# A change to a kernel

A Trainium2 kernel in raw Bass. Each change is traced through the code before it is run; then its result is given, and at the end why.

## The inputs

From the reference program:

~~~python
D_MODEL = 1024
BATCH = 1
SEQ = 256
DEPTH = 2
N_EVEN = (DEPTH + 1) // 2
N_ODD = DEPTH // 2
EPS = 1e-6
CONF_WIDTH = D_MODEL // 2
CONF_KERNEL = 31
LRU_WIDTH = D_MODEL // 2
LRU_HEADS = 8
LRU_HEAD_DIM = LRU_WIDTH // LRU_HEADS
LRU_CONV = 4
LRU_C = 8.0
AB_IN = 2 * CONF_WIDTH + 2 * LRU_WIDTH
AB_OUT = CONF_WIDTH + LRU_WIDTH
ML_HEADS = 8
ML_V_DIM = D_MODEL
ML_HEAD_V = ML_V_DIM // ML_HEADS
ML_HEAD_QK = ML_HEAD_V // 2
ML_QK_DIM = ML_HEADS * ML_HEAD_QK
ML_CHUNK = 64
ML_IN = 2 * ML_QK_DIM + 2 * ML_V_DIM + 2 * ML_HEADS
D_FF = int(math.ceil(8 * D_MODEL / 3 / 256)) * 256
GRID_W = 64
CTX_LEN = 256
N_Q_HEADS = 8
N_KV_HEADS = 2
GQA_GROUP = N_Q_HEADS // N_KV_HEADS
HEAD_DIM = 64
WINDOW = 128
ATT_BLOCK = 128
ROPE_BASE = 10000.0
Q_DIM = N_Q_HEADS * HEAD_DIM
KV_DIM = N_KV_HEADS * HEAD_DIM
SG_GROUPS = 8
SG_HEAD = 64
SG_WIDTH = SG_GROUPS * SG_HEAD
SG_CHUNK = 128
EVEN_IN = Q_DIM + 2 * KV_DIM + 2 * SG_WIDTH
EVEN_MIX = Q_DIM + SG_WIDTH
CONV_WIDTH = D_MODEL
def setup_inputs(seed=0):
    out = dict(first_inputs(seed))
    for name, value in second_inputs(seed + 1).items():
        if name != "x":
            out[name + "_2"] = value
    return out
def setup_inputs(seed=0):
    import zlib
    import numpy as np
    out = dict(_drawn_inputs(seed))
    spreads = {}
    factors = {'lru_b_a': 8.0,
     'lru_b_x': 8.0,
     'ctx_2': 6.314,
     'c_ctx_2': 2.826,
     'b_ada_2': 2.928,
     'g_norm2_2': 3.016,
     'attn_sink_2': 8.0,
     'g_sgu_2': 6.092,
     'b_spatial_2': 6.629,
     'b_router_group_2': 8.0,
     'b_router_expert_2': 8.0}
    for name, (base, spread) in spreads.items():
        noise = np.random.default_rng([zlib.crc32(name.encode()), seed]).standard_normal(out[name].shape)
        drawn = base * np.exp(spread * noise) if base else spread * noise
        out[name] = __import__('jax').numpy.asarray(drawn.astype(out[name].dtype))
    for name, factor in factors.items():
        out[name] = (out[name] * factor).astype(out[name].dtype)
    return out
~~~

## The kernel

This version passes the check below. Parts that the changes do not touch are left out, as marked.

~~~python
from contextlib import ExitStack
import concourse.bass as bass
from concourse import mybir
F32 = mybir.dt.float32
ALU = mybir.AluOpType
ACT = mybir.ActivationFunctionType
AX = mybir.AxisListType.X
P = 128
D = 1024
KT = D // P
T = 256
TT = T // P
DFF = 2816
FT = DFF // P
CH = 512
RING = 6
SLOT = KT * CH
EPS = 1e-6
WORK = 12080
HALF = 512
HTL = HALF // P
# ... lines 22 to 25 left out
HEADS = 8
# ... lines 27 to 31 left out
CAP = 64
PAIR = 2 * CAP
# ... lines 34 to 62 left out
        self.engine, self.given, self.taken = engine, {}, {}
    def give(self, instruction, sem):
        instruction.then_inc(sem, 1)
        self.given[sem] = self.given.get(sem, 0) + 1
    def take(self, sem, n=1):
        self.taken[sem] = self.taken.get(sem, 0) + n
        self.engine.wait_ge(sem, self.taken[sem])
# ... lines 70 to 72 left out
def build(nc, a, out):
    with ExitStack() as ctx:
        def sb(name, shape):
            return ctx.enter_context(nc.sbuf_tensor(name, shape, F32))
        def sem(name):
            return ctx.enter_context(nc.semaphore(name))
        ring = sb("ring", [P, RING, SLOT])
        x = sb("x", [P, KT, T])
        h = sb("h", [P, KT, T])
        sq = sb("sq", [P, KT, T])
        work = sb("work", [P, WORK])
        vec = sb("vec", [P, NVEC])
        con = sb("con", [P, NCON])
        misc = sb("misc", [33, NROW])
        ones = sb("ones", [P, P])
        zeros = sb("zeros", [P, T])
        bd = sb("bd", [P, 2, HTL, P])
        gw = sb("gw", [P, KT, 16])
        rw = sb("rw", [P, 2, KT, NLOG])
        wsp = sb("wsp", [P, HEADS, P])
        bsp = sb("bsp", [HEADS, P])
        sgu_g = sb("sgu_g", [P, HALF])
        sink = sb("sink", [P, 8])
        silu_c = sb("silu_c", [P, KT, 2])
        ada = sb("ada", [P, 2, 48, 2])
        scale_g = sb("scale_g", [P, 5, KT])
        rstd = sb("rstd", [P, T])
        root = sb("root", [P, T])
        root_c = sb("root_c", [P, T])
        eps = sb("eps", [P, 1])
# ... lines 103 to 108 stand in the diff
            return vec[:, VEC[name][0]:VEC[name][0] + VEC[name][1]]
        def cst(name, n=P):
            return con[0:n, CON[name][0]:CON[name][0] + CON[name][1]]
        def rowv(name):
            return misc[32:33, ROW[name][0]:ROW[name][0] + ROW[name][1]]
        def region(at, *shape, n=P):
            size = 1
            for s in shape:
                size *= s
            assert at + size <= WORK
            w = work[0:n, at:at + size]
            if len(shape) == 2:
                return w.rearrange("p (a b) -> p a b", a=shape[0])
            return w
# ... lines 123 to 125 left out
        tri = cst("tri")
        window = cst("window").rearrange("p (a b) -> p a b", a=TT)
        sel8 = misc[0:8, 0:8 * P].rearrange("p (a b) -> p a b", a=8)
        selb = misc[0:8, 8 * P:SELS].rearrange("p (a b) -> p a b", a=4)
        ones_row = ones[32:33, :]
# ... lines 131 to 139 left out
        ymix = region(9348, KT, T)
        taps = sq[:].rearrange("p a b -> p (a b)").rearrange("p (a b) -> p a b", a=TAPS)
        ff = region(0, FT, T)
        made = region(FT * T + 4 * T, 2, 2 * 512).rearrange("p a (w c) -> p a w c", w=2)
        sgt = region(FT * T, 2, T)
        fft = region(FT * T + 2 * T, 2, T)
        q_m = region(0, HTL, T)
        k_m = region(1024, HTL, T)
# ... lines 148 to 160 stand in the diff
        u_a = region(1024, HTL, T)
        z_a = region(2048, TT, HALF)
        zc = region(3072, TT, HALF)
        kd = region(4096, 2, 2 * T)
# ... lines 165 to 202 left out
        tiles_act = sem("tiles_for_act")
        tiles_dve = sem("tiles_for_dve")
        memsets = sem("memsets_done")
        vchain = sem("vector_step_done")
        achain = sem("scalar_step_done")
        down_part = sem("down_part_done")
        out_stored = sem("out_stored")
# ... lines 210 to 217 stand in the diff
        S = {n: sem(n) for n in names}
        layer_names = ("diag row_full row_copied gate_full gate_sig gate_freed up_full up_freed hid_ready "
                       "down_done masks_ready weights_turned spread_ready gathered xg_ready gated half_done hid_turned hg_ready yt_ready scattered").split()
        E = [{n: sem(f"expert_{n}_{l}") for n in layer_names} for l in range(2)]
        chunks = []
        def chunk(src, nk=KT, cols=CH):
            chunks.append((src, nk, cols))
# ... lines 225 to 229 left out
        def ffn_chunks(l):
            for c in range(6):
                n = min(CH, DFF - c * CH)
                chunk(a["w_ff_gate"][l, c, :, :, 0:n], cols=n)
                chunk(a["w_ff_up"][l, c, :, :, 0:n], cols=n)
                for i in range(2):
                    ada_chunks.append(len(chunks))
                    chunk(a["w_ada"][l, 2 * c + i])
            for c in range(2):
                for k0 in range(0, FT, KT):
# ... lines 240 to 246 stand in the diff
        ffn_chunks(1)
        chunk(a["w_even_kv"], cols=256)
        for c in range(3):
            chunk(a["w_even"][c])
# ... lines 251 to 259 left out
        moe_first.append(len(chunks))
# ... lines 261 to 265 left out
        bank_of = {tiles_act: [], tiles_dve: []}
# ... lines 267 to 270 left out
        def _(pe):
# ... lines 272 to 277 left out
            def open_bank(b):
                if owner[b] is not None:
                    pe.wait_ge(*owner[b])
            def close_bank(b, last, full, free, reads=1):
                turn.give(last, full)
                bank_of[full].append(b)
                freed[free] = freed.get(free, 0) + reads
                owner[b] = (free, freed[free])
            def next_bank():
                state["bank"] = (state["bank"] + 1) % 4
                open_bank(state["bank"])
                return state["bank"]
            def stat_bank():
                state["stat"] ^= 1
                open_bank(4 + state["stat"])
                return 4 + state["stat"]
            def next_chunk():
                n = state["chunk"]
                state["chunk"] += 1
                pe.wait_ge(slot_loaded[n % RING], 16 * (n // RING + 1))
                _, nk, cols = chunks[n]
                return n, ring[:, n % RING, 0:nk * cols].rearrange("p (k c) -> p k c", k=nk)
            def release(n, full):
                released[n] = (full, turn.given[full])
            def product(w, m, rhs, full, free, ready=None, nready=KT):
                b = next_bank()
                nk = rhs.shape[1]
                for k in range(nk):
                    if ready is not None and k < nready:
                        turn.take(ready)
                    last = mm(ps[:, b, 0:T], w[:, k, m * P:(m + 1) * P], rhs[:, k, :],
                              start=(k == 0), stop=(k == nk - 1))
                close_bank(b, last, full, free)
                return b
            def dense(rhs, full, free, ready=None, nready=KT):
                n, w = next_chunk()
                for m in range(w.shape[2] // P):
                    product(w, m, rhs, full, free, ready, nready)
                    ready = None
                release(n, full)
            def stats(n=KT):
                b = stat_bank()
                for k in range(n):
                    turn.take(S["squares"])
                    last = mm(ps[:, b, 0:T], ones[:], sq[:, k, :], start=(k == 0), stop=(k == n - 1))
                close_bank(b, last, tiles_act, S["roots"])
            def ada_sums(l, c):
                for w in range(conditions(l, c)):
                    turn.take(S["ada_made"])
                    b = stat_bank()
                    for m in range(4):
                        last = mm(ps[:, b, 2 * m:2 * m + 2], made[:, c % 2, w, m * P:(m + 1) * P], ones[:, 0:2],
# ... lines 330 to 336 stand in the diff
            b = stat_bank()
            close_bank(b, mm(ps[:, b, 0:8], ones_row, rowv("sink"), start=True, stop=True),
                       tiles_act, S["rows_spread"])
            stats()
            dense(h, tiles_act, S["glu_gate"], S["h_ready"])
            dense(h, tiles_dve, S["glu"])
            dense(h, tiles_act, S["rec_in"])
            dense(h, tiles_act, S["gelu_in"])
            pe.wait_ge(blocks_loaded, 64)
            for j in range(HTL):
                turn.take(S["lru_conv"])
                for g in range(2):
                    b = next_bank()
                    close_bank(b, mm(ps[:, b, 0:T], bd[:, g, j, :], xr[:, j, :], start=True, stop=True),
                               tiles_act, S["lru_gate"])
            turn.take(S["glu"], HTL)
            for n in range(PE_CONV * CK):
                j, k = HTL - PE_CONV + n // CK, n % CK
                if k == 0:
                    b = next_bank()
                turn.take(S["tap_ready"])
                last = mm(ps[:, b, 0:T], taps[:, n % TAPS, :], cpad[:, j, k:k + T], start=(k == 0), stop=(k == CK - 1))
                if k == CK - 1:
                    close_bank(b, last, tiles_act, S["tiles_convolved"])
                elif n % (TAPS // 2) == TAPS // 2 - 1:
                    turn.give(last, S["taps_used"])
            b = stat_bank()
            for j in range(HTL):
                turn.take(S["conf_conv"] if j < HTL - PE_CONV else S["tiles_convolved"])
                last = mm(ps[:, b, 0:T], ones[:], cv[:, j, :], start=(j == 0), stop=(j == HTL - 1))
            close_bank(b, last, tiles_dve, S["ln_mean"])
            stats(HTL)
            def project_norm(src, nready):
                dense(src, tiles_act, S["proj_copied"], S["mixed"], nready)
                dense(src, tiles_act, S["proj_copied"])
                stats()
            project_norm(ymix, HTL)
            def ffn(l):
                stats()
                ready = S["h_ready"]
                for c in range(6):
                    ng, wg = next_chunk()
                    nu, wu = next_chunk()
                    for m in range(wg.shape[2] // P):
                        gate_bank.append(product(wg, m, h, tiles_act, S["ffn_gate_read"], ready))
                        ready = None
                        product(wu, m, h, tiles_dve, S["hidden"])
# ... lines 384 to 386 left out
                    release(ng, tiles_dve)
                    release(nu, tiles_dve)
# ... lines 389 to 392 left out
                for c in range(2):
# ... lines 394 to 396 left out
                    for b in range(4):
                        open_bank(b)
                    for k0 in range(0, FT, KT):
                        n, w = next_chunk()
                        nk = w.shape[1]
                        for m in range(4):
# ... lines 403 to 407 left out
                            if k0 + nk == FT:
                                close_bank(m, last, tiles_act, S["proj_copied"])
                        if k0 + nk < FT:
                            turn.give(last, down_part)
                        release(n, down_part if k0 + nk < FT else tiles_act)
# ... lines 413 to 416 left out
            dense(h, tiles_act, S["mq"], S["h_ready"])
            dense(h, tiles_act, S["mk"])
            b = stat_bank()
            for t in range(TT):
                for k in range(KT):
                    mm(ps[:, b, 16 * t:16 * t + 16], h[:, k, t * P:(t + 1) * P], gw[:, k, :],
# ... lines 423 to 430 stand in the diff
                for t in range(TT):
# ... lines 432 to 487 stand in the diff
            stats()
            n, w = next_chunk()
            product(w, 0, hc, tiles_act, S["kraw_ready"], S["hc_ready"])
            product(w, 0, h, tiles_act, S["kraw_ready"], S["h_ready"])
            b = next_bank()
            for t in range(4):
                src = hc if t < 2 else h
                for k in range(KT):
                    last = mm(ps[:, b, t * P:(t + 1) * P], src[:, k, (t % 2) * P:(t % 2 + 1) * P],
                              w[:, k, P:2 * P], start=(k == 0), stop=(k == KT - 1))
            close_bank(b, last, tiles_act, S["vals"])
            release(n, tiles_act)
            dense(h, tiles_act, S["qraw_ready"])
            dense(h, tiles_act, S["u_gelu"])
            n, w = next_chunk()
            for t in range(TT):
                b = next_bank()
                for k in range(KT):
                    last = mm(ps[:, b, :], h[:, k, t * P:(t + 1) * P], w[:, k, :], start=(k == 0), stop=(k == KT - 1))
                close_bank(b, last, tiles_act, S["z_gelu"])
            release(n, tiles_act)
            turn.take(S["kraw_ready"], 2)
            for kv in range(2):
                b = next_bank()
                close_bank(b, mm(ps[:, b, 0:T], perm[:, 1 + kv, :], kraw[:, 0, :], start=True, stop=True),
                           tiles_act, S["k_ctx"])
                b = next_bank()
                mm(ps[:, b, 0:T], perm[:, 1 + kv, :], kraw[:, 1, :], start=True, stop=True)
                close_bank(b, mm(ps[:, b, T:2 * T], perm[:, 3 + kv, :], kraw[:, 1, :], start=True, stop=True),
# ... lines 517 to 557 left out
            for j in range(HTL):
                b = next_bank()
                for t in range(TT):
                    mm(ps[:, b, t * P:(t + 1) * P], selb[:, j, :], bsp[:], start=True, stop=False,
                       skip_group_check=True)
# ... lines 563 to 566 left out
                close_bank(b, last, tiles_dve, S["mixed"])
# ... lines 568 to 574 left out
            def experts(l):
# ... lines 576 to 617 left out
                for b in range(4, 8):
                    close_bank(b, mm(ps[:, b, :], zeros[:, 0:P], con[:, 0:512], start=False, stop=True,
                                     skip_group_check=True), tiles_dve, S["x_added"], reads=2)
# ... lines 621 to 626 left out
            def all_tokens(e_, first):
                with pe.Fori(0, NEXP // 2) as i:
                    for e in range(2):
# ... lines 630 to 633 left out
                        mm(ps[:, 3, P:T], ones[:], dg[:, e, P:T], start=True, stop=True).then_inc(e_["row_full"], 1)
# ... lines 635 to 656 left out
            def gathered_tokens(e_, first):
# ... lines 658 to 697 left out
                def down(i):
# ... lines 699 to 701 left out
                    for c in range(2):
                        for k in range(HTL):
                            for e in range(2):
                                at = k * PAIR + e * CAP
# ... lines 706 to 733 left out
            ready = S["h_ready"]
            for free, full in (("cgate", tiles_act), ("cvalue", tiles_dve)) * 2 + (("bgate", tiles_act),) * 2:
                dense(h, full, S[free], ready)
                ready = None
# ... lines 738 to 742 left out
        def _(sp):
            for dst, src in ((vec[:], a["vec"]), (con[:], a["con"]), (misc[32:33, :], a["row"]), (misc[0:8, 0:SELS], a["sel"]), (gw[:], a["gate_w"]),
                             (rw[:], a["router_w"]), (wsp[:], a["w_sp"]), (bsp[:], a["b_sp"])):
                sp.dma_start(dst, src).then_inc(consts_loaded, 16)
# ... lines 747 to 750 left out
            def put(n):
                src, nk, cols = chunks[n]
                sp.dma_start(ring[:, n % RING, 0:nk * cols].rearrange("p (k c) -> p k c", k=nk), src).then_inc(
                    slot_loaded[n % RING], 16)
            def load_experts(l):
# ... lines 756 to 764 left out
                def rest(done):
                    with sp.Fori(0, NEXP // 2 - 1) as i:
                        for j, (w, e) in enumerate(order):
                            s_, per, at = done(w, e)
                            sp.wait_ge(s_, per * i + at)
# ... lines 770 to 772 left out
                    for j, (w, e) in enumerate(order):
                        n = first + 3 * NEXP + j
                        if n < len(chunks):
                            s_, per, at = done(w, e)
                            sp.wait_ge(s_, per * (NEXP // 2 - 1) + at)
# ... lines 778 to 785 left out
            load_experts(0)
            for n in range(moe_first[0] + 3 * NEXP + RING, moe_first[1]):
                load(n)
            load_experts(1)
# ... lines 790 to 797 stand in the diff
            where = iter(bank_of[tiles_act])
            def A(out_, in_, f, bias=0.0, scale=1.0, **kw):
                return nc.scalar.activation(out_, in_, f, bias=bias, scale=scale, **kw)
            def tile():
                turn.take(tiles_act)
                return ps[:, next(where), :]
            def squares(src, ready=None, n=KT):
                for k in range(n):
                    if ready is not None:
                        turn.take(ready)
                    turn.give(A(sq[:, k, :], src[:, k, :], ACT.Square), S["squares"])
            def norm_root(count, to=root):
                turn.give(A(to[:], tile()[:, 0:T], ACT.Sqrt, bias=eps[:], scale=1.0 / count), S["roots"])
            def ada_out(l, c):
                for w in range(conditions(l, c)):
# ... lines 813 to 819 stand in the diff
                                  a["lru_w"][g, half]).then_inc(blocks_loaded, 16)
            act.wait_ge(consts_loaded, 16 * 8)
            turn.give(A(silu_c[:], v("c").rearrange("p (a b) -> p a b", b=2), ACT.Sigmoid), S["c_sigmoid"])
            turn.give(A(sgu_g[:], tile()[:, 0:HALF], ACT.Copy), S["rows_spread"])
            turn.give(A(sink[:], tile()[:, 0:8], ACT.Copy), S["rows_spread"])
            act.wait_ge(x_loaded, 16)
            squares(x)
            norm_root(D)
            b_in = v("ab_b_in")
            for j in range(HTL):
                turn.give(A(sgate[:, j, :], tile()[:, 0:T], ACT.Sigmoid, bias=b_in[:, 4 + j:5 + j]), S["glu_gate"])
            for j in range(HTL):
                turn.give(A(rpad[:, j, LK - 1:], tile()[:, 0:T], ACT.Identity, bias=b_in[:, 12 + j:13 + j]),
                          S["rec_in"])
            for j in range(HTL):
                turn.give(A(gin[:, j, :], tile()[:, 0:T], ACT.Gelu_apprx_tanh, bias=b_in[:, 8 + j:9 + j]),
                          S["gelu_in"])
            for j in range(HTL):
                turn.give(A(th[:, j, :], tile()[:, 0:T], ACT.Sigmoid, bias=v("b_a")[:, j:j + 1]), S["lru_gate"])
                turn.give(A(bx[:, j, :], tile()[:, 0:T], ACT.Sigmoid, bias=v("b_x")[:, j:j + 1]), S["lru_gate"])
            turn.take(S["lam_abs"])
            turn.give(A(lamt[:, 4:8], lamt[:, 0:4], ACT.Exp, scale=-1.0), achain)
            turn.own(achain)
            turn.give(A(lamt[:, 8:12], lamt[:, 4:8], ACT.Ln, bias=1.0), S["lam_ln"])
            turn.take(S["lam_rate"])
            turn.own(S["lru_gate"])
            for j in range(HTL):
                last = A(th[:, j, :], th[:, j, :], ACT.Tanh, scale=lamt[:, 16 + j:17 + j])
# ... lines 848 to 864 left out
            def project_norm(l=None):
                for m in range(KT):
                    if m == KT // 2 and l is not None:
                        ada_out(l, 10)
                        ada_out(l, 11)
                    turn.give(A(h[:, m, :], tile()[:, 0:T], ACT.Copy), S["proj_copied"])
                    turn.own(S["proj_copied"])
                    turn.give(A(sq[:, m, :], h[:, m, :], ACT.Square), S["squares"])
                norm_root(D)
            def ffn(l):
                squares(x, S["x_ready"])
# ... lines 876 to 881 left out
                project_norm(l)
            project_norm()
            ffn(0)
            squares(x, S["x_ready"])
            norm_root(D)
            mb = v("ml_b")
            for j in range(HTL):
                turn.give(A(q_m[:, j, :], tile()[:, 0:T], ACT.Identity, bias=mb[:, j:j + 1]), S["mq"])
            turn.take(S["kb_scaled"])
# ... lines 891 to 919 stand in the diff
            act.dma_start(ctxr[:], a["ctx"]).then_inc(ctx_loaded, 16)
            act.wait_ge(ctx_loaded, 16)
            squares(ctxr)
            norm_root(D, root_c)
            squares(x, S["x_ready"])
            norm_root(D)
            for s in range(2):
                turn.give(A(kraw[:, s, :], tile()[:, 0:T], ACT.Copy), S["kraw_ready"])
            turn.give(A(v_a[:], tile().rearrange("p (a b) -> p a b", a=4), ACT.Copy), S["vals"])
            for j in range(HTL):
                turn.give(A(q_a[:, j, :], tile()[:, 0:T], ACT.Copy), S["qraw_ready"])
            for j in range(HTL):
                turn.give(A(u_a[:, j, :], tile()[:, 0:T], ACT.Gelu), S["u_gelu"])
            for t in range(TT):
                turn.give(A(z_a[:, t, :], tile(), ACT.Gelu), S["z_gelu"])
            for kv in range(2):
                turn.give(A(kd[:, kv, 0:T], tile()[:, 0:T], ACT.Copy), S["k_ctx"])
            turn.take(S["z_centred"])
            for t in range(TT):
                turn.give(A(z_a[:, t, :], zc[:, t, :], ACT.Square, accum_out=small[:, 4 + t:5 + t]), S["z_sq"])
            turn.own(S["z_sq"])
            turn.give(A(small[:, 6:8], small[:, 4:6], ACT.Sqrt, bias=eps[:], scale=1.0 / HALF), S["z_root"])
            def att_exp(i):
                turn.take(S["maxima"])
                turn.give(A(pexp[:, i % 2, :], sm[:, i % 2, :], ACT.Exp, bias=small[:, 10 + i % 2:11 + i % 2],
                            accum_out=small[:, 12 + i % 2:13 + i % 2]), achain)
                turn.own(achain)
                turn.give(A(small[:, 14 + i % 2:15 + i % 2], sink[:, i // 2:i // 2 + 1], ACT.Exp,
                            bias=small[:, 10 + i % 2:11 + i % 2]), S["exps"])
# ... lines 949 to 964 left out
            def experts(l):
# ... lines 966 to 977 left out
                with act.If(most > CAP):
                    with act.Fori(0, NEXP // 2) as i:
                        for e in range(2):
                            act.wait_ge(e_["row_full"], 2 * i + e + 1)
                            A(gb[:, e, :], ps[:, 3, 0:T], ACT.Copy).then_inc(e_["row_copied"], 1)
# ... lines 983 to 985 left out
                with act.Else():
                    def slots_in(pair):
                        for b in range(2):
                            act.wait_ge(e_["gathered"], 2 * pair + b + 1)
                            A(xg[:, 4 * b:4 * b + 4, :], ps[:, 3 - b, :].rearrange("p (a b) -> p a b", a=4),
                              ACT.Copy).then_inc(e_["xg_ready"], 1)
# ... lines 992 to 994 left out
                    def rows_out(i):
                        act.wait_ge(e_["half_done"], i + 1)
                        A(yt[:, 0:512], ps[:, 0, :], ACT.Copy).then_inc(e_["yt_ready"], 1)
                        act.wait_ge(e_["down_done"], i + 1)
                        A(yt[:, 512:D], ps[:, 1, :], ACT.Copy).then_inc(e_["yt_ready"], 1)
# ... lines 1000 to 1018 left out
        def _(dve):
            turn = Turns(dve)
            where = iter(bank_of[tiles_dve])
            gates = iter(gate_bank)
            V = nc.vector
            def step(instruction, signal=vchain):
                turn.give(instruction, signal)
                turn.own(signal)
            def tile():
                turn.take(tiles_dve)
                return ps[:, next(where), :]
            def stt(out_, in0, scalar, in1, op0, op1):
                return V.scalar_tensor_tensor(out=out_, in0=in0, scalar=scalar, in1=in1, op0=op0, op1=op1)
            def inverse_root(src=root):
                turn.take(S["roots"])
                step(V.reciprocal(rstd[:], src[:]))
            def pre_norm(g):
                inverse_root()
                for k in range(KT):
                    turn.give(stt(h[:, k, :], x[:, k, :], g[:, k:k + 1], rstd[:], ALU.mult, ALU.mult), S["h_ready"])
            def post_norm(g):
                inverse_root()
                for k in range(KT + 1):
                    if k < KT:
                        turn.give(stt(h[:, k, :], h[:, k, :], g[:, k:k + 1], rstd[:], ALU.mult, ALU.mult), vchain)
                    if k:
                        turn.own(vchain, k < KT)
                        turn.give(V.tensor_tensor(x[:, k - 1, :], x[:, k - 1, :], h[:, k - 1, :], ALU.add),
                                  S["x_ready"])
# ... lines 1048 to 1054 stand in the diff
            turn.take(S["c_sigmoid"])
            step(V.tensor_tensor(silu_c[:], silu_c[:], v("c").rearrange("p (a b) -> p a b", b=2), ALU.mult),
                 S["silu_c"])
            dve.wait_ge(x_loaded, 16)
            pre_norm(gain("pre_mix_g", 0))
            b_in = v("ab_b_in")
            for j in range(HTL):
                turn.take(S["glu_gate"])
                step(stt(cpad[:, j, CK - 1:], tile()[:, 0:T], b_in[:, j:j + 1], sgate[:, j, :], ALU.add, ALU.mult),
                     S["glu"])
            def conv(dst, src, w, bias, taps, done, tiles=HTL):
                for k in range(taps):
                    for j in range(tiles):
                        s, wk = src[:, j, k:k + T], w[:, j * taps + k:j * taps + k + 1]
                        if k == 0:
                            turn.give(V.tensor_scalar(dst[:, j, :], s, wk, bias[:, j:j + 1], ALU.mult, ALU.add), vchain)
                            continue
                        turn.own(vchain, tiles - 1)
                        last = stt(dst[:, j, :], s, wk, dst[:, j, :], ALU.mult, ALU.add)
# ... lines 1074 to 1080 left out
            step(stt(lamt[:, 12:16], v("lam"), -1.0, zeros[:, 0:4], ALU.mult, ALU.max))
            step(V.tensor_tensor(lamt[:, 12:16], lamt[:, 12:16], lamt[:, 8:12], ALU.add))
# ... lines 1083 to 1110 left out
                step(V.tensor_tensor(ymix[:, j, :], cv[:, j, :], sgate[:, j, :], ALU.mult), S["mixed"])
            def ada_make(l, c, half):
# ... lines 1113 to 1119 left out
                for k in range(half * KT // 2, (half + 1) * KT // 2):
                    for w in ws:
                        to, by = made[:, c % 2, w, :], silu_c[:, k, w:w + 1]
                        if k:
                            turn.own(vchain, len(ws) - 1 - (w if k == KT - 1 else 0))
                            last = stt(to, slot[:, k, :], by, to, ALU.mult, ALU.add)
# ... lines 1126 to 1142 left out
            step(V.tensor_copy(gtok[:], tile()[:, 0:32].rearrange("p (a b) -> p a b", a=TT)), S["gates_tok"])
            step(V.tensor_copy(ghead[:, 0:2, :], tile()[0:8].rearrange("p (a b) -> p a b", a=2)), S["gates_head"])
            step(stt(ghead[:, 2, :], ghead[:, 1, :], -1.0, ghead[:, 1, :], ALU.mult, ALU.max), S["f_abs"])
            turn.take(S["f_ln"])
# ... lines 1147 to 1178 stand in the diff
            step(V.tensor_tensor(ada[:, :, :, 0], ada[:, :, :, 0], bias, ALU.add))
            step(V.tensor_tensor(ada[:, 0, 0:16, 1], ada[:, 0, 0:16, 1], bias[:, 0, 0:16], ALU.add))
            for i, (l, part, w, g) in enumerate(((0, 1, 0, "g_norm1"), (0, 1, 1, "g_norm1"), (0, 4, 0, "g_norm2"),
                                                 (1, 1, 0, "g_norm1"), (1, 4, 0, "g_norm2"))):
                step(stt(scale_g[:, i, :], ada[:, l, 8 * part:8 * part + 8, w], 1.0, gain(g, l), ALU.add, ALU.mult))
            def modulated_norm(dst, src, which, l, part, w, ready, from_root=root):
                inverse_root(from_root)
                for k in range(KT + 1):
                    if k < KT:
                        turn.give(stt(dst[:, k, :], src[:, k, :], scale_g[:, which, k:k + 1], rstd[:],
                                      ALU.mult, ALU.mult), vchain)
                    if k:
                        turn.own(vchain, k < KT)
                        turn.give(V.tensor_scalar(dst[:, k - 1, :], dst[:, k - 1, :],
                                                  ada[:, l, 8 * part + k - 1, w:w + 1], None, ALU.add), ready)
                turn.own(ready)
            modulated_norm(hc, ctxr, 1, 0, 0, 1, S["hc_ready"], root_c)
            modulated_norm(h, x, 0, 0, 0, 0, S["h_ready"])
            for kv in range(2):
                src = tile()
                step(V.tensor_tensor(rope_t[:, 0, :], src[:, 0:T], cos, ALU.mult))
                step(V.tensor_tensor(rope_t[:, 1, :], src[:, T:2 * T], sin, ALU.mult), S["k_rope_read"])
                step(V.tensor_tensor(kd[:, kv, T:2 * T], rope_t[:, 0, :], rope_t[:, 1, :], ALU.add))
            turn.take(S["qraw_ready"], HTL)
# ... lines 1203 to 1244 left out
                step(V.tensor_tensor(mix[:, HTL + j, :], tile()[:, 0:T], u_a[:, j, :], ALU.mult), S["mixed"])
# ... lines 1246 to 1303 left out
            def masks(e_, pair):
                for e in range(2):
                    for t in range(TT):
                        at, col = slice(e * CAP, (e + 1) * CAP), bass.ds(2 * pair + e, 1)
# ... lines 1308 to 1373 left out
                step(V.tensor_tensor(cvo[:, k, :], cvo[:, k, :], bg[:, k, :], ALU.mult), S["mixed"])
# ... lines 1375 to 1393 left out
def shape_constants():
# ... lines 1395 to 1410 left out
        both = np.zeros((P, P), f32)
# ... lines 1412 to 1426 left out
    sel8 = np.broadcast_to((eight[:, None] == eight[None, :])[:, :, None], (8, 8, P)).reshape(8, -1)
# ... lines 1428 to 1498 left out
~~~

## The check

Each version is built for the chip and then run in the instruction-level simulator with its race detector on. The run must end, and the outputs must be finite and agree with the reference within bounds. A version can fail by a data race, a semaphore race, a deadlock, NaN or inf, wrong values, a read of memory that it has not written, or a refusal by the build. The simulator fills memory that was never written with NaN and refuses most reads of bytes that still belong to an earlier tile.

## Change 1, to the kernel above

~~~diff
--- before.py
+++ after.py
@@ -103,6 +103,7 @@
         small = sb("small", [P, 64])
         lamt = sb("lamt", [P, 32])
         tmp = sb("tmp", [P, 2, T])
+        hot = sb("hot", [P, HEADS, HEADS])
         crowd = ctx.enter_context(nc.sbuf_tensor("crowd", [P, 1], mybir.dt.int32))
         ps = ctx.enter_context(nc.psum_tensor("ps", [P, 8, 512], F32))
         def v(name):
@@ -148,13 +149,12 @@
         v_m = region(2048, TT, D)
         so = region(4096, KT, T)
         y_m = region(6144, KT, T)
-        darg = region(8192, 2, 384)
-        dexp = region(8960, 2, 384)
-        pm = region(9728, 2, 384)
-        absd = region(10496, 2, T)
-        gtok = region(11008, TT, 16)
-        acol = region(11040, TT, 8)
-        ghead = region(11056, 4, T, n=8)
+        dexp = region(8192, HEADS, 384)
+        gtok = region(11264, TT, 16)
+        acol = region(11296, TT, 8)
+        darg = region(11312, 2, 384)
+        pm = region(11312, 2, 384)
+        ghead = bd[0:8].rearrange("p a b c -> p (a b c)").rearrange("p (a b) -> p a b", a=4)
         ctxr = region(0, KT, T)
         hc = region(2048, KT, T)
         q_a = region(0, HTL, T)
@@ -210,8 +210,8 @@
         names = ("rows_spread c_sigmoid silu_c ada_raw squares roots x_ready x_added h_ready hc_ready glu_gate glu "
                  "rec_in gelu_in lru_conv ada_made lru_gate lam_abs lam_ln lam_rate lru_tanh lru_root conf_conv tap_ready taps_used tiles_convolved ln_mean "
                  "ln_centred ln_normed ln_sigmoid mixed proj_copied ffn_sig ffn_gate_read hidden kb_scaled mq mk mo mv "
-                 "gates_tok gates_head f_abs f_ln gate_a gate_m gate_expm acol_ready exponents decays weighted absden "
-                 "den_read head_out head_roots kraw_ready vals qraw_ready u_gelu z_gelu z_centred z_sq z_root z_normed "
+                 "gates_tok gates_head f_abs f_ln gate_a row_max gate_m gate_expm acol_ready exponents decays weighted "
+                 "den_read head_out sums_read f_sum f_root f_ready kraw_ready vals qraw_ready u_gelu z_gelu z_centred z_sq z_root z_normed "
                  "k_ctx k_rope_read q_rope_read rotated scores_read maxima exps probs pt_ready att_out logits_read "
                  "router_max router_exp router_done router_gap router_gexp cgate cvalue bgate "
                  "htok_ready chosen_ready crowd_ready").split()
@@ -240,7 +240,7 @@
                     nk = min(KT, FT - k0)
                     chunk(a["w_ff_down"][l, c, :, k0:k0 + nk, :], nk=nk)
         ffn_chunks(0)
-        for c in (0, 1, 4, 5, 2, 3):
+        for c in (0, 1, 2, 3, 4, 5):
             chunk(a["ml_w_in"][c])
         for c in range(2):
             chunk(a["ml_w_out"][c])
@@ -330,7 +330,7 @@
                                   start=True, stop=True)
                     close_bank(b, last, tiles_act, S["ada_raw"])
             pe.wait_ge(consts_loaded, 16 * 8)
-            pe.wait_ge(memsets, 6)
+            pe.wait_ge(memsets, 7 + HEADS)
             b = stat_bank()
             close_bank(b, mm(ps[:, b, 0:HALF], ones_row, rowv("g_sgu"), start=True, stop=True),
                        tiles_act, S["rows_spread"])
@@ -423,8 +423,14 @@
                        start=(k == 0), stop=False)
                 last = mm(ps[:, b, 16 * t:16 * t + 16], ones_row, rowv("gate_b"), start=False, stop=True)
             close_bank(b, last, tiles_dve, S["gates_tok"])
-            for c in range(2):
-                dense(h, tiles_act, S["mo"])
+            def values(w, c, t):
+                b = next_bank()
+                for k in range(KT):
+                    mm(ps[:, b, :], h[:, k, t * P:(t + 1) * P], w[:, k, :], start=(k == 0), stop=False)
+                last = mm(ps[:, b, :], ones_row, rowv("v_b")[:, c * CH:(c + 1) * CH], start=False, stop=True)
+                close_bank(b, last, tiles_act, S["mv"])
+            n, w = next_chunk()
+            values(w, 0, 0)
             turn.take(S["gates_tok"])
             b = stat_bank()
             for g in range(2):
@@ -432,56 +438,80 @@
                     last = nc.tensor.transpose(ps[0:8, b, (2 * g + t) * P:(2 * g + t + 1) * P],
                                                gtok[:, t, 8 * g:8 * g + 8], ident)
             close_bank(b, last, tiles_dve, S["gates_head"])
-            for c in range(2):
-                n, w = next_chunk()
-                for t in range(TT):
-                    b = next_bank()
-                    for k in range(KT):
-                        mm(ps[:, b, :], h[:, k, t * P:(t + 1) * P], w[:, k, :], start=(k == 0), stop=False)
-                    last = mm(ps[:, b, :], ones_row, rowv("v_b")[:, c * CH:(c + 1) * CH], start=False, stop=True)
-                    close_bank(b, last, tiles_act, S["mv"])
-                release(n, tiles_act)
+            values(w, 0, 1)
+            release(n, tiles_act)
+            n, w = next_chunk()
+            values(w, 1, 0)
             turn.take(S["gate_a"])
             b = stat_bank()
             for t in range(TT):
                 last = nc.tensor.transpose(ps[:, b, 8 * t:8 * t + 8], ghead[:, 0, t * P:(t + 1) * P],
                                            ident[0:8, 0:8])
             close_bank(b, last, tiles_dve, S["acol_ready"])
+            turn.take(S["row_max"])
+            for i in range(HEADS // 2):
+                b = (6, 7, 4, 5)[i]
+                open_bank(b)
+                mm(ps[:, b, 0:T], sel8[:, 2 * i, :], ghead[:, 2, :], start=True, stop=True)
+                close_bank(b, mm(ps[:, b, T:2 * T], sel8[:, 2 * i + 1, :], ghead[:, 2, :], start=True, stop=True),
+                           tiles_dve, S["exponents"], reads=2)
+            values(w, 1, 1)
+            release(n, tiles_act)
             def head_scores(n):
-                b = next_bank()
-                close_bank(b, mm(ps[:, b, 0:T], sel8[:, n, :], ghead[:, 2, :], start=True, stop=True),
-                           tiles_dve, S["exponents"])
                 b = next_bank()
                 lo = 64 * (n % 2)
                 kk, qq = k_m[lo:lo + 64, n // 2, :], q_m[lo:lo + 64, n // 2, :]
                 mm(ps[:, b, 0:T], kk[:, 0:P], qq, start=True, stop=True)
                 close_bank(b, mm(ps[:, b, T:T + P], kk[:, P:T], qq[:, P:T], start=True, stop=True),
                            tiles_dve, S["weighted"])
-            turn.take(S["gate_expm"])
+            def head_squares(n):
+                turn.take(S["squares"])
+                return mm(ps[0:8, 5, 0:T], hot[:, n, :], sq[:, n, :], start=(n == 0), stop=(n == HEADS - 1),
+                          skip_group_check=True)
+            def out_gate(m):
+                product(gate_chunk[m // 4][1], m % 4, h, tiles_act, S["mo"])
+                if m % 4 == 3:
+                    release(gate_chunk[m // 4][0], tiles_act)
             turn.take(S["mq"], 4)
             turn.take(S["mk"], 4)
-            turn.take(S["mv"], 4)
             head_scores(0)
             head_scores(1)
+            turn.take(S["mv"], 4)
+            gate_chunk = []
             for n in range(HEADS):
                 turn.take(S["weighted"])
+                b = 6 + n % 2
+                open_bank(b)
+                mm(ps[:, b, 0:T], v_m[:, 0, n * P:(n + 1) * P], pm[:, n % 2, 0:T], start=True, stop=False,
+                   skip_group_check=True)
+                close_bank(b, mm(ps[:, b, P:T], v_m[:, 1, n * P:(n + 1) * P], pm[:, n % 2, T:T + P],
+                                 start=False, stop=True, skip_group_check=True), tiles_act, S["head_out"])
+                if n == 0:
+                    open_bank(4)
+                mm(ps[0:8, 4, 0:T], hot[:, n, :], pm[:, n % 2, 0:T], start=(n == 0), stop=False,
+                   skip_group_check=True)
+                last = mm(ps[0:8, 4, P:T], hot[:, n, :], pm[:, n % 2, T:T + P], start=False,
+                          stop=(n == HEADS - 1), skip_group_check=True)
+                if n == HEADS - 1:
+                    close_bank(4, last, tiles_act, S["den_read"])
+                if n == 1:
+                    open_bank(5)
+                if n:
+                    head_squares(n - 1)
                 if n + 2 < HEADS:
                     head_scores(n + 2)
-                open_bank(7)
-                mm(ps[:, 7, T:2 * T], sel8[:, n, :], ghead[:, 3, :], start=True, stop=True)
-                mm(ps[:, 7, 0:T], ones[:], pm[:, n % 2, 0:T], start=True, stop=False, skip_group_check=True)
-                close_bank(7, mm(ps[:, 7, P:T], ones[:], pm[:, n % 2, T:T + P], start=False, stop=True,
-                                 skip_group_check=True), tiles_act, S["den_read"])
-                open_bank(6)
-                mm(ps[:, 6, 0:T], v_m[:, 0, n * P:(n + 1) * P], pm[:, n % 2, 0:T], start=True, stop=False,
-                   skip_group_check=True)
-                close_bank(6, mm(ps[:, 6, P:T], v_m[:, 1, n * P:(n + 1) * P], pm[:, n % 2, T:T + P],
-                                 start=False, stop=True, skip_group_check=True), tiles_dve, S["head_out"])
+                if n < 6:
+                    if n % 4 == 0:
+                        gate_chunk.append(next_chunk())
+                    out_gate(n)
+            close_bank(5, head_squares(HEADS - 1), tiles_dve, S["sums_read"])
+            out_gate(6)
+            out_gate(7)
+            turn.take(S["f_ready"])
             for n in range(HEADS):
-                turn.take(S["squares"])
-                b = stat_bank()
-                close_bank(b, mm(ps[:, b, 0:T], ones[:], sq[:, n, :], start=True, stop=True),
-                           tiles_act, S["head_roots"])
+                b = next_bank()
+                close_bank(b, mm(ps[:, b, 0:T], sel8[:, n, :], ghead[:, 1, :], start=True, stop=True),
+                           tiles_dve, S["mixed"])
             project_norm(y_m, KT)
             ffn(1)
             stats()
@@ -790,8 +820,11 @@
         @block.gpsimd
         def _(pool):
             for dst, value in ((ones[:], 1.0), (bd[:], 0.0), (cpad[:, :, 0:CK - 1], 0.0), (rpad[:, :, 0:LK - 1], 0.0),
-                               (eps[:], EPS), (zeros[:], 0.0)):
+                               (eps[:], EPS), (zeros[:], 0.0), (hot[:], 0.0)):
                 nc.gpsimd.memset(dst, value).then_inc(memsets, 1)
+            pool.wait_ge(memsets, 7)
+            for n in range(HEADS):
+                nc.gpsimd.memset(hot[:, n, n:n + 1], 1.0).then_inc(memsets, 1)
         @block.scalar
         def _(act):
             turn = Turns(act)
@@ -813,7 +846,7 @@
                     turn.give(A(ada[:, l, 4 * c:4 * c + 4, w], tile()[:, 0:8].rearrange("p (a b) -> p a b", b=2)[:, :, 0],
                                 ACT.Copy), S["ada_raw"])
             act.dma_start(x[:], a["x"]).then_inc(x_loaded, 16)
-            act.wait_ge(memsets, 6)
+            act.wait_ge(memsets, 7 + HEADS)
             for g in range(2):
                 for half in range(2):
                     act.dma_start(bd[64 * half:64 * half + 64, g, :, 64 * half:64 * half + 64],
@@ -891,29 +924,34 @@
             for j in range(HTL):
                 turn.give(A(k_m[:, j, :], tile()[:, 0:T], ACT.Identity, bias=lamt[:, 20 + j:21 + j], scale=0.125),
                           S["mk"])
-            for j in range(KT):
+            def value_out(c, t):
+                turn.give(A(v_m[:, t, c * CH:(c + 1) * CH], tile(), ACT.Copy), S["mv"])
+            def out_gate(j):
                 turn.give(A(so[:, j, :], tile()[:, 0:T], ACT.Sigmoid, bias=mb[:, 8 + j:9 + j]), S["mo"])
+            value_out(0, 0)
             turn.take(S["f_abs"])
             turn.give(A(ghead[:, 2, :], ghead[:, 2, :], ACT.Exp, scale=-1.0), achain)
             turn.own(achain)
             turn.give(A(ghead[:, 2, :], ghead[:, 2, :], ACT.Ln, bias=1.0), S["f_ln"])
-            for c in range(2):
-                for t in range(TT):
-                    turn.give(A(v_m[:, t, c * CH:(c + 1) * CH], tile(), ACT.Copy), S["mv"])
+            value_out(0, 1)
+            value_out(1, 0)
             turn.take(S["gate_m"])
             turn.give(A(ghead[:, 3, :], ghead[:, 3, :], ACT.Exp, scale=-1.0), S["gate_expm"])
-            def decay(n):
+            for n in range(HEADS):
                 turn.take(S["exponents"])
-                turn.give(A(dexp[:, n % 2, :], darg[:, n % 2, :], ACT.Exp, scale=-1.0), S["decays"])
-            decay(0)
-            decay(1)
+                turn.give(A(dexp[:, n, :], darg[:, n % 2, :], ACT.Exp, scale=-1.0), S["decays"])
+            value_out(1, 1)
             for n in range(HEADS):
-                if n + 2 < HEADS:
-                    decay(n + 2)
-                turn.give(A(absd[:, n % 2, :], tile()[:, 0:T], ACT.Abs), S["absden"])
-            squares(y_m, S["head_out"])
-            for n in range(HEADS):
-                turn.give(A(sq[:, n, :], tile()[:, 0:T], ACT.Sqrt, bias=eps[:], scale=1.0 / P), S["head_roots"])
+                num = tile()
+                turn.give(A(sq[:, n, :], num[:, 0:T], ACT.Square), S["squares"])
+                turn.give(A(y_m[:, n, :], num[:, 0:T], ACT.Identity, scale=v("head_g")[:, n:n + 1]), S["head_out"])
+                if n < 6:
+                    out_gate(n)
+            turn.give(A(ghead[:, 0, :], tile()[0:8, 0:T], ACT.Abs), S["den_read"])
+            turn.take(S["f_sum"])
+            turn.give(A(ghead[:, 1, :], ghead[:, 1, :], ACT.Sqrt), S["f_root"])
+            out_gate(6)
+            out_gate(7)
             project_norm()
             ffn(1)
             turn.own(S["roots"])
@@ -1048,7 +1086,7 @@
                 turn.own(S["x_ready"])
             def gain(name, l):
                 return v(name)[:, 8 * l:8 * l + 8]
-            dve.wait_ge(memsets, 6)
+            dve.wait_ge(memsets, 7 + HEADS)
             dve.wait_ge(consts_loaded, 16 * 8)
             step(stt(lamt[:, 0:4], v("lam"), -1.0, v("lam"), ALU.mult, ALU.max), S["lam_abs"])
             step(V.tensor_scalar(lamt[:, 20:24], v("ml_b")[:, 4:8], 0.125, None, ALU.mult), S["kb_scaled"])
@@ -1147,32 +1185,43 @@
             step(stt(ghead[:, 1, :], ghead[:, 1, :], 0.0, ghead[:, 2, :], ALU.min, ALU.subtract))
             step(V.tensor_tensor_scan(ghead[:, 3, :], ghead[:, 1, :], zeros[0:8, 0:T], 0.0, ALU.add, ALU.add))
             step(V.tensor_tensor(ghead[:, 0, :], ghead[:, 0, :], ghead[:, 3, :], ALU.subtract), S["gate_a"])
-            step(V.tensor_tensor_scan(ghead[:, 2, :], ghead[:, 0, :], ghead[:, 0, :], 0.0, ALU.max, ALU.max))
+            step(V.tensor_tensor_scan(ghead[:, 2, :], ghead[:, 0, :], ghead[:, 0, :], 0.0, ALU.max, ALU.max),
+                 S["row_max"])
             step(V.tensor_tensor(ghead[:, 3, :], ghead[:, 3, :], ghead[:, 2, :], ALU.add), S["gate_m"])
             step(V.tensor_copy(acol[:], tile()[:, 0:16].rearrange("p (a b) -> p a b", a=TT)), S["acol_ready"])
-            def exponents(n):
+            for i in range(HEADS // 2):
                 big = tile()
-                step(stt(darg[:, n % 2, 0:T], big[:, 0:T], acol[:, 0, n:n + 1], tri, ALU.subtract, ALU.max))
-                step(stt(darg[:, n % 2, T:T + P], big[:, P:T], acol[:, 1, n:n + 1], tri[:, 0:P],
-                         ALU.subtract, ALU.max), S["exponents"])
-                return tile()
-            scores = [exponents(0), exponents(1)]
+                for n in (2 * i, 2 * i + 1):
+                    at = (n % 2) * T
+                    if n > 1:
+                        turn.take(S["decays"])
+                    step(stt(darg[:, n % 2, 0:T], big[:, at:at + T], acol[:, 0, n:n + 1], tri,
+                             ALU.subtract, ALU.max))
+                    step(stt(darg[:, n % 2, T:T + P], big[:, at + P:at + T], acol[:, 1, n:n + 1], tri[:, 0:P],
+                             ALU.subtract, ALU.max), S["exponents"])
+            turn.take(S["decays"], 2)
+            def gated_head(n):
+                turn.take(S["head_out"])
+                turn.take(S["mo"])
+                step(V.tensor_tensor(y_m[:, n, :], y_m[:, n, :], so[:, n, :], ALU.mult))
             for n in range(HEADS):
-                turn.take(S["decays"])
-                step(V.tensor_tensor(pm[:, n % 2, :], scores[n][:, 0:384], dexp[:, n % 2, :], ALU.mult),
-                     S["weighted"])
-                if n + 2 < HEADS:
-                    scores.append(exponents(n + 2))
-                turn.take(S["absden"])
-                step(V.tensor_tensor(tmp[:, 0, :], ps[:, 7, T:2 * T], absd[:, n % 2, :], ALU.max), S["den_read"])
-                step(V.reciprocal(tmp[:, 1, :], tmp[:, 0, :]))
-                step(V.tensor_tensor(y_m[:, n, :], tile()[:, 0:T], tmp[:, 1, :], ALU.mult), S["head_out"])
-            turn.take(S["mo"], KT)
+                step(V.tensor_tensor(pm[:, n % 2, :], tile()[:, 0:384], dexp[:, n, :], ALU.mult), S["weighted"])
+                if n > 2:
+                    gated_head(n - 3)
+            turn.take(S["den_read"])
+            turn.take(S["gate_expm"])
+            step(V.tensor_tensor(ghead[:, 0, :], ghead[:, 0, :], ghead[:, 3, :], ALU.max))
+            step(stt(ghead[:, 0, :], ghead[:, 0, :], EPS, ghead[:, 0, :], ALU.mult, ALU.mult))
+            step(V.tensor_scalar(ghead[:, 0, :], ghead[:, 0, :], 1e-30, None, ALU.max))
+            step(stt(ghead[:, 1, :], tile()[0:8, 0:T], 1.0 / P, ghead[:, 0, :], ALU.mult, ALU.add), S["sums_read"])
+            turn.give(V.tensor_copy(small[0:8, 0:1], ghead[:, 1, 0:1]), S["f_sum"])
+            gated_head(5)
+            turn.take(S["f_root"])
+            step(V.reciprocal(ghead[:, 1, :], ghead[:, 1, :]), S["f_ready"])
+            gated_head(6)
+            gated_head(7)
             for n in range(HEADS):
-                turn.take(S["head_roots"])
-                step(V.reciprocal(sq[:, n, :], sq[:, n, :]))
-                step(stt(y_m[:, n, :], y_m[:, n, :], v("head_g")[:, n:n + 1], sq[:, n, :], ALU.mult, ALU.mult))
-                step(V.tensor_tensor(y_m[:, n, :], y_m[:, n, :], so[:, n, :], ALU.mult), S["mixed"])
+                step(V.tensor_tensor(y_m[:, n, :], y_m[:, n, :], tile()[:, 0:T], ALU.mult), S["mixed"])
             ffn(1)
             turn.take(S["ada_raw"], 2)
             bias = v("b_ada").rearrange("p (l m) -> p l m", l=2)
~~~

### Trace

**Step 1. Hunks in order.**
- Buffers: adds `hot` [P,8,8]. `dexp` becomes 8 heads at 8192, `gtok` 11264, `acol` 11296, `darg` and `pm` share 11312, and `ghead` moves into `bd`.
- Semaphores: `absden` and `head_roots` go. `row_max`, `sums_read`, `f_sum`, `f_root`, `f_ready` come.
- Chunk order becomes 0..5, and `memsets` waits rise to 15.
- PE: `values` is interleaved with the gate transposes. Exponents use banks 6,7,4,5 and head outputs banks 6/7. Denominators go to bank 4, square sums to bank 5, output gates to `next_bank`. Eight broadcasts of `ghead[:, 1]` are closed with `S["mixed"]`.
- Pool: memset of `hot`, a wait for 7, then 8 single-column memsets.
- ACT: decays, value copies, squares, `y_m`, `Abs`, `Sqrt` are reordered.
- DVE: exponents for all heads, weighted, `gated_head`, factor computation, final multiplies.

**Step 2. Space in `work`.** `dexp` 8192+3072=11264; `gtok` +32=11296; `acol` +16=11312; `darg` +768=12080=WORK. `bd` holds 2·4·128=1024 floats per partition, equal to 4·256 for `ghead`. `hot` adds 64 floats. The region assertion holds.

**Step 3. Does `pm` overwrite a live `darg`?** DVE takes `decays` for n=2..7 (6), then `turn.take(S["decays"], 2)`, total 8. Every ACT read of `darg` is finished before `pm[:, 0]` is written. In the exponent loop, n=2 waits for decay 1 before refilling slot 0, and n=7 waits for decay 6 before refilling slot 1. Closed.

**Step 4. `hot` and memsets.** The pool gives 7, waits for 7, then gives 8; the consumers wait for 15. The whole-buffer clear precedes the ones by semaphore. `hot[:, n, :]` is a [128,8] stationary operand giving output [8,T] with only row n non-zero. Shapes agree.

**Step 5. Old readers of `bd`.** `bd` is read by the LRU matmuls. `ghead` is first written by DVE after the `gates_head` tile, which PE issues much later. The Trainium skill's TensorE page says matmuls complete in program order, so that tile's signal covers those reads.

**Step 6. Tile order.** For `tiles_dve`, PE closes tok, head, acol, 4 exponents, 8 scores, sums, 8 broadcasts; DVE calls `tile()` in the same order. For `tiles_act`, PE closes q4, k4, values 00, 01, 10, 11, then head n with gate n while n<6, head 6, head 7, denominator, gates 6 and 7. ACT reads exactly that sequence. Chunks 2,3 now feed values and 4,5 feed gates, matching the new list.

**Step 7. Banks 4 to 7.** Exponents use `reads=2`, and each bank gets two `exponents` increments, so the owners are 2, 4, 6, 8. Bank 6 reopens at n=0 after 2, bank 7 at n=1 after 4, bank 4 at n=0 after 6, bank 5 at n=1 after 8. Head n+2 reopens its bank after `head_out` n+1, which ACT posts on the later of its two reads. Bank 4 starts only at n=0 and bank 5 only with head 0, so the accumulation bits are cleared once per group.

**Step 8. Deadlock?** DVE at n=3 posts `weighted` 4, then needs `head_out` 1 and `mo` 1; PE issued gate 0 in trip 0. At n=7 it needs `mo` 5, and gate 4 came in trip 4. For the tail, PE issues head 7, the denominator, the last square sum, then gates 6 and 7. ACT gives `den_read`; DVE gives `f_sum`; ACT gives `f_root` and then handles gates 6 and 7. DVE gives `f_ready` before `gated_head(6)`. No cycle appears.

**Step 9. Algebra.** With d=max(|sum|, exp(-m)), (num/d)/sqrt(mean((num/d)²)+eps) equals num/sqrt(mean(num²)+eps·d²). DVE forms EPS·d², floors it, adds sums/P, and the root and reciprocal follow. ACT already multiplies num by `head_g`, DVE by `so`. The formula agrees.

**Step 10. `f_sum` ordering.** The `tensor_copy` follows a `step` that waited on `sums_read`, so `ghead[:, 1]` is complete. ACT's in-place `Sqrt` takes `f_sum`, posted after that copy's read. DVE's reciprocal takes `f_root`. This also orders the `small` write before later DVE work.

**Step 11. The broadcast banks.** PE runs, for n=0..7, `b = next_bank()`, a matmul of `sel8[:, n, :]` and `ghead[:, 1, :]`, and `close_bank(..., tiles_dve, S["mixed"])`. Eight groups rotate over four banks, so n=4 reuses n=0's bank. Which value guards it? `close_bank` computes `freed[free] = freed.get(free, 0) + reads`, which counts only bank closures under that semaphore.

`mixed` is also given without any bank closure. In layer 0, `step(V.tensor_tensor(ymix[:, j, :], ...), S["mixed"])` raises it, and `project_norm(ymix, HTL)` has PE take 4. So `mixed` is at least 4 before this block. No earlier printed closure uses it; the other printed one, in the `selb` loop, comes later.

**Step 12. Values by hand.** Broadcasts 0..3 record owners (mixed,1), (mixed,2), (mixed,3), (mixed,4). DVE's read of broadcast 0 raises `mixed` to 5, and its read of 3 raises it to 8. At n=4 `open_bank` waits for `mixed >= 1`, already true. n=5, 6 and 7 wait for 2, 3 and 4, also true. The guards needed were 5..8.

**Step 13. Does another wait close it?** After `turn.take(S["f_ready"])` the PE loop has no other take. `f_ready` precedes DVE's `gated_head(6)`, `gated_head(7)` and all eight broadcast reads. PE can therefore write n=4 into n=0's bank before or while DVE reads it. `tiles_dve` orders DVE after the PE write it wants, but not PE after DVE's read. `project_norm` takes `mixed` only after all eight matmuls.

The old code gave `mixed` here from SBUF-only work; its `head_roots` closures had one matching increment per bank. The initial value of `freed` lies in left-out lines. The printed `.get(free, 0)` form shows a count starting at zero, and the diff adds no offset of 4.

**Step 14. Weighing.** The unguarded reuse of four PSUM banks comes first. It is a write after an unordered read, and it would also give heads 0..3 the factors of heads 4..7. With the race detector on, the forecast is a data race between the PE broadcast for head 4 and the DVE read for head 0. The only reserve is a hidden initial offset in `freed`.

Verdict before the run: it fails with a data race (chance of passing: 8 in 100).

### Result

The version failed with a data race.

~~~text
PsumBankConflict: PSUM bank conflict (core 0): DVE READ(ps) and the earlier PE WRITE(ps) both use PSUM bank 0, partitions 0-31, and nothing orders them: the earlier instruction is PE instruction #1161 and engine DVE is only synchronized with PE instructions through #1157.
Prior Instruction I-1602 :  PE Matmult wait:S[mixed]>=1 out=[dt.float32@ps_set:[[4096, 128], [1, 256]]] in=[dt.float32@bd_set+256:[[1024, 8], [1, 256]], dt.float32@misc_set+512:[[1632, 8], [1, 128]]] start_tensor_calc=True stop_tensor_calc=True tile_size=(32, 128) tile_position=(0, 0)  update:S[tiles_for_dve]++1
Current Instruction I-7025 : DVE TensorTensor wait:S[tiles_for_dve]>=44 out=[dt.float32@work_set+6144:[[12080, 128], [1, 256]]] in=[dt.float32@work_set+6144:[[12080, 128], [1, 256]], dt.float32@ps_set:[[4096, 128], [1, 256]]] op=AluOpType.mult  update:S[mixed]++1
~~~

## Trying a fix

Steps 11 to 13 already found this fault. PE instruction #1161, waiting only for `S[mixed]>=1`, is broadcast 4 in bank 0; DVE, synchronized through #1157, broadcast 0, is still entitled to read there. Repair: start `freed` for `mixed` at the four increments PE already took.

~~~diff
--- before.py
+++ after.py
@@ -509,4 +509,5 @@
             out_gate(7)
             turn.take(S["f_ready"])
+            freed[S["mixed"]] = turn.taken[S["mixed"]]
             for n in range(HEADS):
                 b = next_bank()
~~~

PE has taken 4 of `mixed`, so the owners become 5 to 12 and broadcasts 4 to 7 wait for 5 to 8, posted by the DVE reads of broadcasts 0 to 3. DVE needs nothing from a later broadcast for those reads, so no cycle forms. The `selb` closures move on to 13 to 16, which four further increments reach. The reserve is an increment of `mixed` in left-out lines, or a fault after this block that the stop hid. Chance of passing: 85 in 100.

The patched version passed the check.

The pass confirms that starting the closure count of `mixed` at PE's four takes closes the gap; the patched version was not run on a chip. This is a cure: broadcasts 4 to 7 wait for the reads of the same banks, and no part of the change is given up. The shifted `selb` closures, which had the same offset, were not tested alone. The forecast's reserve about increments of `mixed` concerns lines that are not printed; the pass shows no race from one.

## Why change 1 failed

The rule comes from the code: `open_bank` is by itself safe only when the recorded value is not below the count to which that bank's reader raises the semaphore. Before the change, `head_roots` kept the two counts equal.

On a chip the fault does harm. The Trainium skill's PSUM page says that a TensorE write and a VectorE read in one bank and quadrant at once raise `PSUM_COLLISION`, and the read mostly returns wrong data. If PE gets ahead without overlap, head 0 gets head 4's factor (not run).

The trace in hindsight. The forecast before the first run was right. Steps 11 to 13 decided it: they set the closure count of `mixed` against its unrelated increments and showed that no other wait lies between.

The printed wait settles the doubt of steps 13 and 14 about a hidden initial offset in `freed`: there is none. It also confirms step 11, which spoke only of printed closures of `mixed`: none came earlier. The wrong factors that step 14 names for heads 0 to 3 are a possible outcome; the run stopped at the conflict and showed no values.

Steps 12 and 13 hold but stop at the broadcasts. The first product of `project_norm(y_m, KT)` reopens the bank of broadcast 4, and without the patch both its `open_bank` and its first take of `mixed` wait only for 5, while the DVE read of broadcast 4 raises `mixed` to 9. The patch raises that owner to 9 as well.

To carry over. When a change makes an existing semaphore the release signal of a PSUM bank, compare the helper's closure count with every increment that the semaphore receives up to the one by that bank's reader. Increments without a closure let the wait pass too soon once the bank is reused, and that is a fault unless another wait orders the reuse after the read.
